# A change to a kernel

A Trainium2 kernel in raw Bass. Each change is traced through the code before it is run; then its result is given, and at the end why.

## The inputs

From the reference program:

~~~python
D_MODEL = 1024
BATCH = 1
SEQ = 256
DEPTH = 2
HEAD_DIM = 64
A_WIDTH = D_MODEL // 2
A_HEADS = A_WIDTH // HEAD_DIM
DILATED_BRANCHES = ((128, 1), (512, 4), (2048, 16))
BLOCK = 128
B_WIDTH = D_MODEL // 2
B_GROUPS = 4
B_GROUP_CH = B_WIDTH // B_GROUPS
CHUNK = 128
C_WIDTH = D_MODEL // 2
CONV_WIDTH = 31
D_WIDTH = D_MODEL // 2
D_HEADS = D_WIDTH // HEAD_DIM
N_BUCKETS = 32
MAX_DISTANCE = 2048
N_GROUPS = 4
EXPERTS_PER_GROUP = 4
N_EXPERTS = N_GROUPS * EXPERTS_PER_GROUP
EXPERT_TOP_K = 2
D_EXPERT = D_MODEL // 2
EPS = 1e-6
NEG = -1e30
N_EVEN = (DEPTH + 1) // 2
N_ODD = DEPTH // 2
DEPTH_2 = 1
GRID_W = 64
D_A = D_MODEL
A_BLOCKS = 16
A_BW = D_A // A_BLOCKS
CONV_W = 4
RG_C = 8.0
N_HEADS = 16
D_B = N_HEADS * HEAD_DIM
WIN_R = 8
WIN_C = 16
IN_SPLITS = (D_A, D_A, D_B, D_B, D_B, D_B, D_MODEL, D_MODEL)
IN_COLS = sum(IN_SPLITS)
_drawn_inputs = setup_inputs
def setup_inputs(seed=0):
    out = dict(first_inputs(seed))
    for name, value in second_inputs(seed + 1).items():
        if name != "x":
            out[name + "_2"] = value
    return out
def setup_inputs(seed=0):
    import zlib
    import numpy as np
    out = dict(_drawn_inputs(seed))
    spreads = {}
    factors = {'ev_gmlp_ln_g': 3.842,
     'ev_gmlp_ln_b': 8.0,
     'ev_b_s': 2.827,
     'od_b_dw': 7.937,
     'od_conv_ln_g': 2.678,
     'od_conv_ln_b': 8.0,
     'moe_b_group': 8.0,
     'moe_b_router': 8.0,
     'g_pre_2': 3.391,
     'b_r_f_2': 50.764,
     'b_i_f_2': 29.635,
     'b_r_b_2': 59.419,
     'b_i_b_2': 29.833,
     'rpb_2': 8.0,
     'g_final_2': 8.53,
     'conv_b_2': 4.234}
    for name, (base, spread) in spreads.items():
        noise = np.random.default_rng([zlib.crc32(name.encode()), seed]).standard_normal(out[name].shape)
        drawn = base * np.exp(spread * noise) if base else spread * noise
        out[name] = __import__('jax').numpy.asarray(drawn.astype(out[name].dtype))
    for name, factor in factors.items():
        out[name] = (out[name] * factor).astype(out[name].dtype)
    return out
~~~

## The kernel

This version passes the check below. Parts that the changes do not touch are left out, as marked.

~~~python
from contextlib import ExitStack
import numpy as np
import concourse.bass as bass
from concourse import mybir
F32 = mybir.dt.float32
BF16 = mybir.dt.bfloat16
I32 = mybir.dt.int32
ALU = mybir.AluOpType
ACT = mybir.ActivationFunctionType
AX = mybir.AxisListType.X
P = 128
D = 1024
KT = D // P
S = 256
# ... lines 15 to 35 left out
K_ID, K_GE, K_LT, K_ONE, K_NEG, K_NAM, K_IOTA, K_W = 0, 128, 256, 384, 512, 640, 704, 832
# ... lines 37 to 92 left out
def program(nc, a, out):
    ctx = ExitStack()
    with ctx:
        named = {}
        def sem(name):
            if name not in named:
                named[name] = ctx.enter_context(nc.semaphore(name))
            return named[name]
# ... lines 101 to 125 left out
        ps = [ctx.enter_context(nc.psum_tensor(f"bank{n}", [P, 512], F32)) for n in range(8)]
# ... lines 127 to 194 left out
        ident = kc[:, K_ID:K_ID + P]
        ge = kc[:, K_GE:K_GE + P]
        lt = kc[:, K_LT:K_LT + P]
        ones = kc[:, K_ONE:K_ONE + P]
# ... lines 199 to 306 left out
        def _(sp):
# ... lines 308 to 351 left out
        def _(pe):
# ... lines 353 to 392 left out
                if t:
                    mm.then_inc(unit_done if b else bank_full[k0], 1)
            def quarter_by_token(name, lhs, q):
                b, part = divmod(q, 2)
                if q == 0:
                    held[name] = weights()
                k0 = bank_of(name, b)
                for k in range(4 * part, 4 * part + 4):
                    mm = pe.matmul(ps[k0][:, :], lhs[:, k, b * P:(b + 1) * P], held[name][:, k, :],
                                   start=(k == 0), stop=(k == KT - 1))
                if part:
                    mm.then_inc(unit_done if b else bank_full[k0], 1)
            def by_token(name, lhs, middle=lambda: None, order=range(KT), arrived=lambda b, k: None):
                w = weights()
                for b in range(TT):
                    if b:
                        middle()
                    k0 = bank_of(name, b)
                    for i, k in enumerate(order):
                        arrived(b, k)
                        mm = pe.matmul(ps[k0][:, :], lhs[:, k, b * P:(b + 1) * P], w[:, k, :],
                                       start=(i == 0), stop=(i == KT - 1))
                    mm.then_inc(unit_done if b else bank_full[k0], 1)
            def group_main(group, parts=range(4)):
                bank, side = group_bank(group), group // 6
                for r in parts:
                    if r == 0 and group in (0, 6):
                        pe.wait_ge(sem("setup_ready"), 4 if group else 1)
                    elif r == 0:
                        pe.wait_ge(sem("ada_ready"), 4 * group)
                    w = weights(2048)
                    for k in (2 * r, 2 * r + 1):
                        for g in range(4):
                            mm = pe.matmul(bank[32 * g:32 * g + 32, :], c_rep[:, side, k, :],
                                           w[:, k % 2, 512 * g:512 * g + 512], start=(k == 0), stop=(k == KT - 1),
                                           tile_position=(0, 32 * g))
                    mm.then_inc(unit_done, 1)
            def group_whole(group, last):
                pe.wait_ge(sem("ada_ready"), 4 * group)
                pe.wait_ge(sem("modulation_summed"), summed_at(unit_of[f"ada{last}"]))
                part = sum_of(last)
                for g in range(4):
                    mm = pe.matmul(group_bank(group)[32 * g:32 * g + 32, :], ones[:, 0:32],
# ... lines 436 to 441 stand in the diff
                for c in range(4):
                    mm = pe.matmul(ps[4][:, 4 * c:4 * c + 4], part[:, c * P:(c + 1) * P], one_of_32,
                                   start=True, stop=True)
                mm.then_inc(sem("ada_cols_full"), 1)
            def last_columns():
                pe.wait_ge(sem("ada_ready"), 28)
                for n in (28, 29):
                    pe.wait_ge(sem("modulation_summed"), summed_at(unit_of[f"ada{n}"]))
                    part = sum_of(n)
                    for c in range(4):
                        o = 4 * (n - 28) + c
                        mm = pe.matmul(ps[4][:, o:o + 1], part[:, c * P:(c + 1) * P], ones[:, 0:1],
                                       start=True, stop=True)
                mm.then_inc(sem("ada_cols_full"), 1)
            def gate_row(name, b):
                if b == 0:
                    pe.wait_ge(sem("diag_ready"), "BD".index(name[-1]) + 1)
                k0 = bank_of(name, b)
                pe.matmul(ps[k0][:, :], ones, gate_diag[:, b * 512:(b + 1) * 512], start=True, stop=True)\
                  .then_inc(bank_full[k0], 1)
            def turn_x():
                pe.wait_ge(sem("xn_ready_act"), 1)
                pe.wait_ge(sem("xn_ready_dve"), 1)
                for b in range(4):
                    for k in (2 * b, 2 * b + 1):
                        for t in range(TT):
                            o = (k % 2) * S + t * P
                            mm = pe.transpose(ps[b][:, o:o + P], xn[:, t, k * P:(k + 1) * P], ident)
                    mm.then_inc(sem("turned"), 1)
            def turn_half(r, t, part):
                for k in range(4 * part, 4 * part + 4):
                    mm = pe.transpose(turned_bank(r, t, part)[:, k % 4 * P:k % 4 * P + P],
                                      xn[:, t, k * P:(k + 1) * P], ident)
                return mm
            def turn_tile(r, t):
                no = r - 1
                pe.wait_ge(sem("xn_dve"), 2 * no + t + 1)
                if t == 1:
                    pe.wait_ge(sem("xn_act"), no + 1)
                for part in range(2):
                    turn_half(r, t, part).then_inc(sem("tile_turned"), 1)
            def state_there(r):
                def arrived(k):
                    if r == 0:
                        engine, n = ("dve" if k % 4 >= 2 else "act"), 2 * (k // 4) + (k % 2 if k else 1)
                    else:
                        engine, n = ("act", k) if k < 4 else ("dve", k - 4)
                    pe.wait_ge(sem(f"hT_{engine}"), 4 * r + n + 1)
                return arrived
            def turn_rows(which, blocks):
                rows_wait(pe, which)
                for n, rows in blocks:
                    mm = pe.transpose(ps[5][:, n * P:n * P + rows], stage[0:rows, n, :], ident[0:rows, 0:rows])
                mm.then_inc(sem("cv_full"), 1)
            pe.wait_ge(sem("kc_loaded"), 16)
            turn_rows("urgent", ((0, P),))
            group_main(0, (0,))
            pe.wait_ge(sem("onehot_loaded"), 32)
            pe.wait_ge(sem("constants_ready"), 1)
            pe.matmul(ps[7][0:8, 0:384], rel_ext[0:64, :], onehot[0:64, :], start=True, stop=True)\
              .then_inc(sem("setup_full"), 1)
# ... lines 503 to 508 stand in the diff
            mm.then_inc(sem("setup_full"), 1)
# ... lines 510 to 515 stand in the diff
                ks, qs = ([v[64 * half:64 * half + 64, p, :] for half in range(2)] for v in (kT, qT))
                for half in range(2):
                    pe.matmul(ps[6 + half][:, 0:S], qs[half][:, P:S], ks[half], start=True, stop=True)
                for half in range(2):
                    pe.matmul(ps[6 + half][:, S:S + P], qs[half][:, 0:P], ks[half][:, 0:P], start=True, stop=True)\
                      .then_inc(sem("scores_full"), 1)
            def stick_scores(p):
                pe.wait_ge(sem("o_taken"), 8 if p < 3 else 10)
                banks = [stick_bank(2 * p + half) for half in range(2)]
                ks, qs = ([v[64 * half:64 * half + 64, p, :] for half in range(2)] for v in (kT, qT))
                for half in range(2):
                    pe.matmul(banks[half][:, 0:S], ks[half][:, 0:P], qs[half], start=True, stop=True)
                for half in range(2):
                    pe.matmul(banks[half][:, S:S + P], ks[half][:, P:S], qs[half][:, P:S], start=False, stop=True,
                              skip_group_check=True).then_inc(sem("scores_full"), 1)
            def stick_sums(p):
                for h in (2 * p, 2 * p + 1):
                    pe.wait_ge(sem("probs_ready"), 8 + h + 1)
                    sp_h, bank = sp_sb[:, h % 4, :], stick_bank(h)
                    pe.matmul(bank[:, 0:S], neg_ge, sp_h[:, 0:S], start=False, stop=True, skip_group_check=True)
                    pe.matmul(bank[:, S:S + P], neg_ge, sp_h[:, S:S + P], start=False, stop=True,
                              skip_group_check=True)
                    pe.matmul(bank[:, P:S], neg_ones, sp_h[:, S:S + P], start=False, stop=True,
                              skip_group_check=True).then_inc(sem("probsT_full"), 1)
            def stick_values(p):
                pe.wait_ge(sem("probsT_ready"), 8 + 2 * p + 2)
                bank = stick_bank(2 * p)
                outs = [bank[64 * half:64 * half + 64, 0:S] for half in range(2)]
                vs = [v_tok[:, :, 64 * (2 * p + half):64 * (2 * p + half) + 64] for half in range(2)]
                for half in range(2):
                    pe.matmul(outs[half], vs[half][:, 0, :], att_sb[:, half, 0:S], start=True, stop=True)
                for half in range(2):
                    mm = pe.matmul(outs[half][:, P:S], vs[half][:, 1, :], att_sb[:, half, S:S + P], start=False, stop=True,
                                   skip_group_check=True)
                mm.then_inc(sem("o_full"), 2)
            def pair_scores(p):
                if p:
                    pe.wait_ge(sem("max_ready"), 8 + 2 * p)
                for t in range(TT):
                    for half in range(2):
                        q, k = (v[64 * half:64 * half + 64, p % 4, :] for v in (qT, kT))
                        mm = pe.matmul(ps[6 + half][:, t * S:(t + 1) * S], q[:, t * P:(t + 1) * P], k,
                                       start=True, stop=True)
                        if t:
                            mm.then_inc(sem("scores_full"), 1)
            def turn_near(h):
# ... lines 562 to 567 left out
                for m, blk in enumerate((p[:, 0:P], p[:, S:S + P], p[:, P:S], p[:, S + P:2 * S])):
                    mm = pe.transpose(ps[5][:, m * P:(m + 1) * P], blk, ident)
                mm.then_inc(sem("probsT_full"), 1)
            def pair_values(p):
# ... lines 572 to 575 left out
                        c = 64 * (2 * p % 8 + half)
                        mm = pe.matmul(ps[4][64 * half:64 * half + 64, 0:S], v_tok[:, t, c:c + 64],
                                       near_prT[half][:, t * S:(t + 1) * S], start=(t == 0), stop=(t == TT - 1),
                                       skip_group_check=True)
                mm.then_inc(sem("o_full"), 2)
            def turn(h):
                pe.wait_ge(sem("probs_ready"), h + 1)
                if h % 2:
                    pe.wait_ge(sem("probsT_ready"), h)
                elif h:
                    pe.wait_ge(sem("o_taken"), h)
                p = pr[:, h % 2, :]
                for m, blk in enumerate((p[:, S:S + P], p[:, 0:P], p[:, P:S])):
                    mm = pe.transpose(ps[5][:, m * P:(m + 1) * P], blk, ident)
                mm.then_inc(sem("probsT_full"), 1)
            def values(p):
                pe.wait_ge(sem("probsT_ready"), 2 * p + 2)
                outs = [ps[5][64 * half:64 * half + 64, 0:S] for half in range(2)]
                vs = [v_tok[:, :, 64 * (2 * p + half):64 * (2 * p + half) + 64] for half in range(2)]
                for half in range(2):
                    pe.matmul(outs[half], vs[half][:, 0, :], dilated_prT[half][:, 0:S], start=True, stop=True)
                for half in range(2):
                    mm = pe.matmul(outs[half][:, P:S], vs[half][:, 1, :], dilated_prT[half][:, S:S + P], start=False,
                                   stop=True, skip_group_check=True)
                mm.then_inc(sem("o_full"), 2)
            def experts(layer):
                first = moe_start[layer]
                gate = ("gateB", "gateD")[layer]
                pe.wait_ge(sem("rw_loaded"), 16 * 7 * (layer + 1))
                group = ROUTED_GROUPS[layer]
                pe.wait_ge(sem("ada_ready"), 4 * group)
                for r in range(2):
                    for g in range(4):
                        state_there(2 * layer + 1)(4 * r + g)
                        mm = pe.matmul(ps[4][32 * g:32 * g + 32, 0:S], rw[:, 4 * r + g, :], hT[:, 4 * r + g, :],
                                       start=(r == 0), stop=(r == 1), tile_position=(0, 32 * g))
                mm.then_inc(sem("routing_sums_full"), 1)
                gate_row(gate, 0)
                pe.wait_ge(sem("constants_ready"), 2 * layer + 2)
                pe.wait_ge(sem("routed"), 4 * layer + 1)
                for t in range(TT):
                    mm = pe.matmul(ps[4][:, S + 20 * t:S + 20 * t + 20], logit_parts[:, t * P:(t + 1) * P], sel,
                                   start=True, stop=True)
                mm.then_inc(sem("routing_sums_full"), 1)
# ... lines 620 to 625 stand in the diff
                pe.matmul(ps[4][:, 400:416], ones, mask[:, 0, :], start=True, stop=False)
                pe.matmul(ps[4][:, 400:416], lt, mask[:, 1, :], start=False, stop=True)
                pe.matmul(ps[4][:, 416:432], ones, mask[:, 0, :], start=True, stop=False)
                pe.matmul(ps[4][:, 416:432], ones, mask[:, 1, :], start=False, stop=True)\
                  .then_inc(sem("routing_sums_full"), 1)
                group_main(group, (3,))
                def left_over():
                    pe.wait_ge(sem("ada_part_taken"), copied_at(group))
                    pe.wait_ge(sem("routed"), 4 * layer + 4)
                    pe.matmul(ps[5][:, 480:512], ones, rt[:, 576:608], start=True, stop=True)\
                      .then_inc(sem("over_full"), 1)
                def clear_sums():
                    taken(pe, gate)
                    pe.wait_ge(sem("constants_ready"), 2 * layer + 3)
                    zero = hidT[:, 0:2, :].rearrange("p a b -> p (a b)").bitcast(BF16)
                    for b in range(4):
                        mm = pe.matmul(ps[b][:, :], zero[:, 0:P], zero, start=True, stop=True, skip_group_check=True)
                def landed(m, j):
                    n = first + m
                    pe.wait_ge(loaded[n % RING], (j + (n // RING + 1)) * 16)
                done = PAIRS * layer
                def gather(j):
                    pe.wait_ge(sem("pick_ready"), j + (done + 1))
                    for b in range(2):
                        for k in range(4 * b, 4 * b + 4):
                            for t in range(TT):
                                mm = pe.matmul(ps[6 + b][:, (k % 4) * P:(k % 4 + 1) * P],
                                               xn[:, t, k * P:(k + 1) * P], pick[:, t, :],
                                               start=(t == 0), stop=(t == TT - 1))
                        mm.then_inc(sem("gather_full"), 1)
                def by_split(what, which, emit, order, ahead=None, first_uneven=None):
                    name = {n: f"{what}_{n}_of_{layer}" for n in ("rare", 1, 3, 2, "done")}
                    def usual():
                        with nc.body(name[2], valid_engines=[pe.engine]):
                            emit(2)
                            leaves = pe.br(name["done"])
                            if ahead is not None:
                                leaves.branch_hint(ahead)
                    def uneven(n):
                        with nc.body(name[n], valid_engines=[pe.engine]):
                            if n == 1 and first_uneven is not None:
                                here = first_uneven
                            else:
                                here = pe.mark_branch_hint_location()
# ... lines 670 to 683 left out
                def chunks(bank, lhs, k, m0, cut, n, start, stop):
                    s0 = (first + m0) % RING
                    for g in range(CHUNKS):
                        col, e = CHUNK * g, int(g >= n)
                        mm = pe.matmul(bank[col:col + CHUNK, :], lhs[:, k, col:col + CHUNK], ring[:, (s0 + e) % RING, cut],
                                       start=start, stop=stop, tile_position=(0, col))
                    return mm
                def gate_up(j, n):
                    pe.wait_ge(sem("x_cur_act"), j + (done + 1))
                    for bank, m0 in ((4, 0), (5, 2)):
                        landed(m0, j)
                        landed(m0 + 1, j)
                        for k in range(KT):
                            if bank == 4 and k == 4:
                                pe.wait_ge(sem("x_cur_dve"), j + (done + 1))
                            mm = chunks(ps[bank], x_cur, k, m0, slice(k * 512, k * 512 + 512), n,
# ... lines 700 to 714 left out
                def turn_hid(j):
                    pe.wait_ge(sem("hid_ready"), j + (done + 1))
                    for f in range(4):
                        mm = pe.transpose(ps[4][:, f * P:(f + 1) * P], hid.rearrange("p (a f) -> p f a", f=4)[:, f, :],
                                          ident)
                    mm.then_inc(sem("hidT_full"), 1)
                def turn_weights(j):
                    pe.wait_ge(sem("pick_g_ready"), j + (done + 1))
                    for t in range(TT):
                        mm = pe.transpose(ps[5][:, t * P:(t + 1) * P], pick_g[:, t, :], ident)
                    mm.then_inc(sem("gT_full"), 1)
                    pe.wait_ge(sem("late_ready"), layer + 1)
                    pe.reg_load(split_reg, split[0:1, layer, bass.ds(j + 1, 1)])
                    landed(4, j)
                    landed(5, j)
                    with pe.If(j < PAIRS - 1):
                        pe.wait_ge(sem("x_cur_act"), j + (done + 2))
                        pe.wait_ge(sem("x_cur_dve"), j + (done + 2))
                def down(j, n):
                    pe.wait_ge(sem("hidT_ready"), j + (done + 1))
                    for half in range(2):
                        for f in range(4):
                            mm = chunks(ps[6 + half], hidT, f, 4,
                                        slice(f * D + half * 512, f * D + half * 512 + 512), n,
                                        f == 0, f == 3)
                        if half == 0:
                            mm.then_inc(sem("down_full"), 1)
                        else:
                            mm.then_inc(unit_done, 2)
                clear_sums()
                pe.wait_ge(sem("pick_ready"), done + 1)
                pe.reg_load(split_reg, split[0:1, layer, 0:1])
                gather(0)
                left_over()
                with pe.Fori(0, PAIRS) as j:
                    which = pe.snap(split_reg)
                    pe.reg_alu(uneven_reg, split_reg, 1, ALU.bitwise_and)
                    ahead = pe.mark_branch_hint_location(uneven_reg)
                    later = []
                    by_split("gate_up", which, lambda n: gate_up(j, n), "usual first", ahead)
                    with pe.If(j > 0):
                        results(j - 1)
                    with pe.If(j < PAIRS - 1):
                        gather(j + 1)
                    turn_hid(j)
                    with pe.If(j > 0):
                        scatter(j - 1)
                    turn_weights(j)
                    by_split("down", which, lambda n: down(j, n), "usual first")
                    pe.wait_ge(sem("g_cur_ready"), j + (done + 1))
                group_columns(group)
                results(PAIRS - 1)
                scatter(PAIRS - 1)
                unit[0] = first + 6 * PAIRS
# ... lines 769 to 774 stand in the diff
                with nc.body(f"late_pe{layer}", valid_engines=[pe.engine]):
                    left_over_tokens(layer)
                nc.switch_bb(f"on_pe{layer}")
            def left_over_tokens(layer):
                r = 2 * layer + 2
                pe.wait_ge(sem("x_half"), 4 * r)
                pe.wait_ge(sem("ada_ready"), 4 * ROUTED_GROUPS[layer] + 4)
                late_experts(layer)
                pe.wait_ge(sem(f"late_xn{layer}"), 1)
                for t in range(TT):
                    for part in range(2):
                        mm = turn_half(r, t, part)
                mm.then_inc(sem(f"late_turned{layer}"), 1)
                pe.br(f"on_pe{layer}")
            def late_experts(layer):
                with pe.Fori(0, LATE) as j:
                    there = pe.value_load(late[0:1, layer, 0, bass.ds(j, 1)], min_val=0, max_val=1)
                    with pe.If(there > 0):
                        for m, w in enumerate(o_w[:2]):
                            pe.wait_ge(sem(f"o_loaded{layer}{m}"), j * 16 + 16)
                            wv = w.rearrange("p (k c) -> p k c", c=512)
                            for c in range(4):
                                for k in range(KT):
                                    mm = pe.matmul(ps[2 * m + c // 2][:, (c % 2) * S:(c % 2) * S + S],
                                                   wv[:, k, c * P:(c + 1) * P], hT[:, k, :],
                                                   start=(k == 0), stop=(k == KT - 1))
                        mm.then_inc(sem(f"o_hid_full{layer}"), 1)
                        pe.wait_ge(sem(f"o_hid_ready{layer}"), j + 1)
                        pe.wait_ge(sem(f"o_loaded{layer}2"), j * 16 + 16)
                        wv = o_w[2].rearrange("p (f c) -> p f c", c=D)
                        for t in range(TT):
                            for half in range(2):
                                for f in range(4):
                                    mm = pe.matmul(ps[4 + 2 * t + half][:, :], o_hidT[:, f, t * P:(t + 1) * P],
                                                   wv[:, f, half * 512:(half + 1) * 512],
                                                   start=(f == 0), stop=(f == 3))
                        mm.then_inc(sem(f"o_y_full{layer}"), 1)
                        pe.wait_ge(sem(f"o_y_taken{layer}"), j + 1)
            by_channel("ev0", hT, arrived=state_there(0))
            pe.wait_ge(sem("cv_ready"), 2)
            turn_rows("taps", ((2, 124), (3, 32)))
            by_channel("ev1", hT)
            def first_dilated():
                for name in ("ev0", "ev1"):
# ... lines 819 to 870 left out
            def mixed_products(r, near_there, far_sem, far_count, group):
# ... lines 872 to 875 left out
                def product(bank, tokens, w, start, done):
                    for k in range(4):
                        mm = pe.matmul(ps[bank][:, :], tokens[:, k, :], w[:, k, :], start=(start and k == 0), stop=(k == 3),
# ... lines 879 to 909 left out
            def late_products():
                near, far = slice(4, 8), slice(0, 4)
                def product(bank, tokens, w, start, done, by=1):
                    for k in range(4):
                        mm = pe.matmul(bank[:, :], tokens[:, k, :], w[:, k, :], start=(start and k == 0), stop=(k == 3),
# ... lines 915 to 949 left out
            def first_scores():
# ... lines 951 to 956 left out
                for ct in range(4):
                    mm = pe.matmul(ps[4][:, S:2 * S], ones, cacc[:, ct, :], start=(ct == 0), stop=(ct == 3))
# ... lines 959 to 968 left out
            for ct in range(4):
                mm = pe.matmul(ps[2][:, S:2 * S], ones, csq[:, ct, :], start=(ct == 0), stop=(ct == 3))
# ... lines 971 to 1048 left out
            def output_products():
                first_cols, last_cols = weights(), weights()
                def product(bank, tokens, w, start=True):
                    for k in range(4):
                        mm = pe.matmul(bank[:, :], tokens[:, k, :], w[:, k, :], start=(start and k == 0), stop=(k == 3),
# ... lines 1054 to 1074 left out
        def _(act):
# ... lines 1076 to 1083 left out
            act.preload_act_table(ACT.Silu)
            def cond(n, c0):
                return act.activation(c_rep[:, n, :, :], bc(cv[:, c0:c0 + KT].unsqueeze(2), [P, KT, 32]), ACT.Silu)
# ... lines 1087 to 1193 left out
            def softplus_log(h):
                b = h % 4
                act.wait_ge(sem("abs_ready"), h + 1)
                step(act.activation(e_sb[:, b, :], e_sb[:, b, :], ACT.Exp))
                step.wait()
                act.activation(e_sb[:, b, :], e_sb[:, b, :], ACT.Ln, bias=1.0).then_inc(sem("log_ready"), 1)
# ... lines 1200 to 1203 left out
            def stick_out(p):
                act.wait_ge(sem("o_full"), 8 + 2 * p + 2)
                act.copy(oT[:, 4 + p, :], stick_bank(2 * p)[:, 0:S]).then_inc(sem("o_taken"), 2)
# ... lines 1207 to 1213 left out
            def pair_out(p):
                act.wait_ge(sem("o_full"), 16 + 2 * p + 2)
                act.copy(oT[:, p, :], ps[4][:, 0:S]).then_inc(sem("o_taken"), 2)
            def dilated_out(p):
                act.wait_ge(sem("o_full"), 2 * p + 2)
                act.copy(oT[:, p, :], ps[5][:, 0:S]).then_inc(sem("o_taken"), 2)
            def early_diagonals(name):
                n = "BD".index(name[-1])
                c0 = (40, 88)[n]
                act.wait_ge(sem("ada_ready"), (12, 24)[n])
                for k in range(KT):
                    ins = act.activation(gate_diag[:, k * P:(k + 1) * P], ident, ACT.Copy,
# ... lines 1226 to 1230 left out
            def experts(layer):
# ... lines 1232 to 1249 left out
                def pair(j, last=False):
                    act.wait_ge(unit_done, j * 6 + done_at(first + 1))
                    act.activation(silu_g, ps[4][:, :], ACT.Silu).then_inc(sem("silu_ready"), 1)
# ... lines 1253 to 1265 left out
            def late_experts(layer):
                with act.Fori(0, LATE) as j:
                    there = act.value_load(late[0:1, layer, 0, bass.ds(j, 1)], min_val=0, max_val=1)
                    with act.If(there > 0):
                        act.wait_ge(sem(f"o_hid_full{layer}"), j + 1)
                        for b in range(2):
                            ins = act.activation(o_silu[:, 2 * b:2 * b + 2, :],
                                                 ps[b][:, :].rearrange("p (a b) -> p a b", b=S), ACT.Silu)
                        ins.then_inc(sem(f"o_silu_ready{layer}"), 1)
            def left_over_tokens(layer):
                act.preload_act_table(ACT.Silu)
                late_experts(layer)
                act.preload_act_table(ACT.Sqrt)
# ... lines 1279 to 1321 left out
                    group_copy(1)
                    root(small[:, MV + 4:MV + 6], "ms_ready", "root_ready", 2)
                if p == 2:
                    both("ev3", uT, ACT.Gelu_apprx_tanh)
            def routed_norm(r):
                no = r - 1
                act.preload_act_table(ACT.Sqrt)
                halves = ((0, 1), (0, 0), (1, 0)) if r == 1 else ((1, 0), (0, 0), (0, 1))
                for n, (t, h) in enumerate(halves):
                    act.wait_ge(sem("x_half"), 4 * no + n + 1)
                    square_half(t, h, mix_squares)
                    if (t, h) == (0, r // 2):
                        act.wait_ge(sem("x_sum"), 4 * no + n + 1)
                        tile_root(0, no, sq(0, h))
                act.wait_ge(sem("x_half"), 4 * no + 4)
                square_half(1, 1, mix_squares)
                act.wait_ge(sem("x_sum"), 4 * no + 4)
                tile_root(1, no, sq(1, 1))
                second_tile(r)
                for t in range(TT):
                    tile_out(r, t)
                act.preload_act_table(ACT.Exp)
            act.wait_ge(sem("gmlp_ready"), 2)
            early_diagonals("gateB")
            routed_norm(1)
            experts(0)
            act.preload_act_table(ACT.Sqrt)
            some = late_flag(0)
            state_norm(2)
            go_on(0, some)
            for t in range(TT):
                tile_out(2, t)
            both("od0", aT)
            both("od1", glT, ACT.Tanh, 0.5)
            act.preload_act_table_set("natural_log_exp_and_others")
            both("od2", qT, scale=0.125)
            group_copy(4)
            both("od3", kT)
            group_copy(5)
            for h in range(3):
                softplus_log(h)
            take("od4", 0, v_tok[:, 0, :])
            softplus_log(3)
            take("od4", 1, v_tok[:, 1, :])
# ... lines 1366 to 1385 stand in the diff
                                     bias=cv[:, CV_LNB + ct:CV_LNB + ct + 1], scale=cv[:, CV_LNG + ct:CV_LNG + ct + 1])
            ins.then_inc(sem("conv_ready"), 1)
            early_diagonals("gateD")
            routed_norm(3)
            act.dma_start(fn_bc, a["final_norm_g"].partition_broadcast(P)).then_inc(sem("last_gains_loaded"), 16)
            experts(1)
            act.preload_act_table(ACT.Sqrt)
            some = late_flag(1)
            state_norm(4)
            go_on(1, some)
            for t in range(TT):
                tile_out(4, t)
            root(small[:, RSTD:RSTD + 2], "ms_ready", "root_ready", 4)
            for i, name in enumerate(("in0", "in1")):
                for b in range(2):
                    c = 4 * i + 2 * b
                    take(name, b, xa_raw[:, c:c + 2, 2:2 + S])
            both("in4", qT, scale=0.125)
            both("in6", kT)
            tokens("in8", v_tok)
            def half_tanh(name, dst, signal=None):
                for b in range(2):
                    if signal is None:
                        take(name, b, dst[:, 2 * b:2 * b + 2, :], ACT.Tanh, 0.5)
                        continue
                    src, _ = full_at(act, name, b)
                    act.activation(dst[:, 2 * b:2 * b + 2, :], src[:, :].rearrange("p (a b) -> p a b", b=S),
                                   ACT.Tanh, scale=0.5).then_inc(sem(signal), 1)
            def recurrence(ct, way):
                n = 2 * ct + way
                act.wait_ge(sem("rg_gates_full"), 2 * ct + 2)
                if ct:
                    act.wait_ge(sem("rg_scanned"), n - 1)
                t, t_i = rg_t[way], rg_ti[way]
                hr, hi = 16 + 16 * way + ct, 24 + 16 * way + ct
                step(act.activation(t, ps[4][:, way * S:way * S + S], ACT.Tanh, scale=0.5, bias=rgc[:, hr:hr + 1]))
                act.activation(t_i, ps[5][:, way * S:way * S + S], ACT.Tanh, scale=0.5, bias=rgc[:, hi:hi + 1])\
                   .then_inc(sem("rg_gates_taken"), 1)
                step.wait()
                c = 8 * way + ct
                step(act.activation(rg_decay[way], t, ACT.Exp, scale=rgt[:, c:c + 1], bias=rgt[:, c:c + 1]))
                step(act.activation(t, t, ACT.Tanh, scale=rgc[:, c:c + 1], bias=rgc[:, c:c + 1]))
            def recurrence_roots():
                step.wait()
                for way in range(2):
                    act.activation(rg_root[way], rg_t[way], ACT.Sqrt).then_inc(sem("rg_root_ready"), 1)
            def evict(name):
# ... lines 1433 to 1446 left out
                if name == "in9":
                    act.wait_ge(sem("o_full"), 16 + 8)
# ... lines 1449 to 1485 left out
            act.preload_act_table(ACT.Sqrt)
# ... lines 1487 to 1502 left out
        def _(dve):
# ... lines 1504 to 1520 left out
                dve.wait_ge(sem("ada_ready"), (4, 10, 16, 22, 28)[r])
# ... lines 1522 to 1676 left out
                   .then_inc(sem("ada_ready"), 4)
# ... lines 1678 to 1680 left out
                   .then_inc(sem("ada_ready"), 2)
# ... lines 1682 to 1717 left out
            def score_max(kind, ahead=0):
# ... lines 1719 to 1723 left out
                bank, p = ps[6 + n % 2], pr[:, n % 2, :]
# ... lines 1725 to 1736 left out
                for m, (cut, n_row, bias) in enumerate(both):
                    step(ttr(by_row(p[:, cut], n_row), by_row(bank[:, cut], n_row), bias, ALU.add, ALU.max, -3e38,
# ... lines 1739 to 1788 left out
            def late_list(layer):
# ... lines 1790 to 1792 left out
                step(dve.tensor_tensor_scan(place, ones[:, 0:EXPERTS], has, 0.0, ALU.mult, ALU.add))
# ... lines 1794 to 2134 left out
            def times_gate_row(tmp, bank, half, read, count):
                dve.tensor_tensor(tmp, bank[:, :], gate_bc[:, half * 512:half * 512 + 512], ALU.mult).then_inc(read, 1)
# ... lines 2137 to 2144 left out
            def routing_constants():
                step(dve.tensor_tensor(sel, ident[:, 0:20], ident[:, 32:52], ALU.add))
                for g in (2, 3):
                    step.wait()
                    ins = dve.tensor_tensor(sel, sel, ident[:, 32 * g:32 * g + 20], ALU.add)
# ... lines 2150 to 2192 left out
            def routed_norm(r, beside_products):
# ... lines 2194 to 2201 left out
                bank = ps[2 * (n % 2)]
                step(dve.tensor_tensor(t0, bank[:, :], gate_bc[:, 512:1024], ALU.mult))
                times_gate_row(t1, bank, 0, sem("product_added"), 2 + 1)
# ... lines 2205 to 2357 left out
            dve.wait_ge(sem("ada_ready"), 30)
# ... lines 2359 to 2452 left out
            def add_product(t, h, bank, done=False):
                dve.wait_ge(sem("product_added"), n_added[0])
                v = half_of(x, t, h)
                ins = dve.tensor_tensor(v, v, bank[:, :], ALU.add)
# ... lines 2457 to 2535 left out
        def _(pool):
            step = Steps(pool, "pool_steps")
            sent = Steps(pool, "pool_sent", 16)
            def load_router(layer):
                with nc.allow_non_contiguous_dma(reason="rows of four logits"):
                    srcs = [a["moe_w_group"][layer]] + [a["moe_w_router"][layer, g] for g in range(4)]
                    for n, src in enumerate(srcs):
                        pool.dma_start(rw[:, :, 4 * n:4 * n + 4], src.rearrange("(p k) g -> p k g", p=P))\
                           .then_inc(sem("rw_loaded"), 16)
                pool.dma_start(rb[:, 0:4], a["moe_b_group"][layer].partition_broadcast(P))\
                   .then_inc(sem("rw_loaded"), 16)
                pool.dma_start(rb[:, 4:20], a["moe_b_router"][layer].rearrange("g e -> (g e)").partition_broadcast(P))\
                   .then_inc(sem("rw_loaded"), 16)
# ... lines 2549 to 2562 left out
            load_router(0)
            def affine_by_row(layer):
                r = 2 * layer + 1
                pool.wait_ge(sem("ada_ready"), (12, 24)[layer])
# ... lines 2567 to 2591 left out
                    which = late[0:1, layer, 1, bass.ds(j, 1)] if not isinstance(j, int) else late[0:1, layer, 1, 0:1]
                    expert = pool.value_load(which, min_val=0, max_val=EXPERTS - 1)
                    for m, w in enumerate((a["moe_w_gate"], a["moe_w_up"], a["moe_w_down"])):
                        order = "e (k p) c -> p (e k) c" if m == 2 else "e (p k) c -> p (e k) c"
                        src = w[layer][bass.ds(expert, 1)].rearrange(order, p=P)
                        pool.dma_start(o_w[m].rearrange("p (k c) -> p k c", c=src.shape[2]), src)\
                            .then_inc(sem(f"o_loaded{layer}{m}"), 16)
                there = pool.value_load(late[0:1, layer, 0, 0:1], min_val=0, max_val=1)
                with pool.If(there > 0):
                    load(0)
                with pool.Fori(1, LATE) as j:
                    there = pool.value_load(late[0:1, layer, 0, bass.ds(j, 1)], min_val=0, max_val=1)
                    with pool.If(there > 0):
                        pool.wait_ge(sem(f"o_y_taken{layer}"), j)
                        load(j)
            def load_bias(pair):
                with nc.allow_non_contiguous_dma(reason="one row per query"):
                    for half, h in ((0, 0), (0, 1), (1, 0), (1, 1)):
                        src = bass.AP(rpb_dram.tensor, (2 * pair + h) * 7 * P + (1 - half) * P + 1,
                                      [[1, GRID], [P, 6], [1, GRID]])
                        dst = bias_n[64 * half:64 * half + 64, pair % 2, h, :].rearrange("p (i c) -> p i c", c=GRID)
                        pool.dma_start(dst, src).then_inc(sem(f"bias_n_loaded{pair % 2}"), 16)
            def load_gates(ct):
                for s_, name in enumerate(("w_r_f_2", "w_i_f_2", "w_r_b_2", "w_i_b_2")):
                    for half in range(2):
                        p0 = 64 * (half if s_ % 2 == 0 else 1 - half)
                        pool.dma_start(rg_w[p0:p0 + 64, ct % 2, s_, :], a[name][0, 2 * ct + half])\
                            .then_inc(sem(f"rg_w_loaded{ct % 2}"), 16)
            def turn_channels(ct):
                for p0 in (0, 64):
                    pool.dma_start(xc_turned[p0:p0 + 64, ct % 2, :], xc[64 - p0:P - p0, ct, :])\
                        .then_inc(sem(f"xc_turned_loaded{ct % 2}"), 16)
            pool.wait_ge(sem("ada_ready"), 8)
            broadcast_gate(0, mod[:, 16:24])
            affine_by_row(0)
            pool.wait_ge(sem("ada_ready"), 12)
            step(pool.memset(rpb_pad[0:16, :, :], 0.0))
            step.wait()
            with nc.allow_non_contiguous_dma(reason="short rows"):
                sent(pool.dma_start(rpb_pad[0:16, :, 48:79], a["rpb_2"][0, :, 4:11, :]))
            sent.wait()
            turned_row = bass.AP(rpb_pad.tensor, rpb_pad.offset + P - 1, [[rpb_pad.ap[0][0], 16], [P, 7], [-1, P]])
            step(pool.tensor_copy(rpb_back[0:16, :, :], turned_row))
            step.wait()
# ... lines 2636 to 2643 stand in the diff
                load_bias(n)
                load_gates(n)
            affine_by_row(1)
            overflow(1)
            pool.wait_ge(sem("xc_ready"), 1)
            for n in range(2):
                turn_channels(n)
            pool.wait_ge(sem("half_gate_ready"), 1)
            broadcast_gate(2, half_gate[:, :])
            for h in range(12):
                if h % 2 == 0:
                    pool.wait_ge(sem("max_ready"), 8 + h + 2)
                    load_bias(h // 2 + 2)
                if h < KT - 2:
                    pool.wait_ge(sem("rg_gates_full"), 2 * h + 2)
                    load_gates(h + 2)
                    turn_channels(h + 2)
_INS = ["x", "c", "rel_bias", "norm1_g", "norm2_g", "w_ada", "b_ada", "ev_w_in", "ev_w_out", "ev_gmlp_ln_g",
        "ev_gmlp_ln_b", "ev_w_s", "ev_b_s", "od_w_in", "od_w_out", "od_w_dw", "od_b_dw", "od_conv_ln_g",
        "od_conv_ln_b", "moe_w_group", "moe_b_group", "moe_w_router", "moe_b_router", "moe_w_gate", "moe_w_up",
        "moe_w_down", "final_norm_g", "c_2", "g_pre_2", "w_c_2", "b_c_2", "w_in_2", "conv_w_2", "conv_b_2",
        "w_r_f_2", "b_r_f_2", "w_i_f_2", "b_i_f_2", "lam_f_2", "w_r_b_2", "b_r_b_2", "w_i_b_2", "b_i_b_2",
        "lam_b_2", "rpb_2", "w_pa_2", "w_pb_2", "w_o_2", "g_final_2"]
def kernel(**inputs):
    import concourse.bacc as bacc
    from concourse.bass_utils import run_bass_kernel_spmd
    nc = bacc.Bacc("TRN2", target_bir_lowering=False, num_devices=1)
    main, early, onehot = tables()
    arrays = {name: np.ascontiguousarray(inputs[name]) for name in _INS}
    arrays |= {"k_main": main, "k_early": early, "k_onehot": onehot}
    sent, aps = {}, {}
    for name, v in arrays.items():
        sent[f"in_{name}"] = v
        aps[name] = nc.dram_tensor(f"in_{name}", v.shape, mybir.dt.from_np(v.dtype), kind="ExternalInput").ap()
    out = nc.dram_tensor("out_0", (1, S, D), F32, kind="ExternalOutput").ap()
    program(nc, aps, out)
    r = run_bass_kernel_spmd(nc, [sent], core_ids=[0])
    return r.results[0]["out_0"]
~~~

## The check

Each version is built for the chip and then run in the instruction-level simulator with its race detector on. The run must end, and the outputs must be finite and agree with the reference within bounds. A version can fail by a data race, a semaphore race, a deadlock, NaN or inf, wrong values, a read of memory that it has not written, or a refusal by the build. The simulator fills memory that was never written with NaN and refuses most reads of bytes that still belong to an earlier tile.

## Change 1, to the kernel above

~~~diff
--- before.py
+++ after.py
@@ -436,6 +436,9 @@
                                    part[:, 512 * g:512 * g + 512], start=True, stop=True, tile_position=(0, 32 * g))
                 mm.then_inc(sem("group_whole"), 1)
             one_of_32 = ident.rearrange("p (g r) -> p r g", r=32)[:, 0, :]
+            def keep_going(times, bank=4):
+                for _ in range(times):
+                    pe.matmul(ps[bank][:, 384:512], ones, ident, start=True, stop=True)
             def group_columns(group):
                 part = group_part(group)
                 pe.wait_ge(sem("ada_part_taken"), copied_at(group))
@@ -503,6 +506,7 @@
             group_main(0, (1,))
             turn_rows("norms", ((1, 116),))
             group_main(0, (2,))
+            keep_going(6, 6)
             pe.wait_ge(sem("ws_loaded"), 16)
             for g in range(4):
                 mm = pe.transpose(ps[6][:, g * P:(g + 1) * P], ws_raw[:, g, :], ident)
@@ -510,6 +514,7 @@
             turn_x()
             group_main(0, (3,))
             group_columns(0)
+            keep_going(6, 7)
             def scores(p):
                 if p:
                     pe.wait_ge(sem("max_ready"), 2 * p)
@@ -620,6 +625,7 @@
                 gate_row(gate, 1)
                 group_main(group, (2,))
                 pe.addr_align(256, 1, 0)
+                keep_going(6, 7)
                 pe.wait_ge(sem("routed"), 4 * layer + 3)
                 mask = rt[:, 512:512 + 32].rearrange("p (t e) -> p t e", e=EXPERTS)
                 pe.matmul(ps[4][:, 384:400], lt, mask[:, 0, :], start=True, stop=True)
@@ -769,6 +775,7 @@
             def state_turned(layer):
                 r = 2 * layer + 2
                 pe.addr_align(256, 0, 0)
+                keep_going((5, 13)[layer])
                 for t in range(TT):
                     turn_tile(r, t)
                 pe.br_cond(pe.snap(split_reg) > 0, f"late_pe{layer}", f"on_pe{layer}")
@@ -1366,20 +1373,25 @@
             act.wait_ge(sem("conv_steps"), 2)
             act.activation(csq[:, :, :], cacc[:, :, :], ACT.Square).then_inc(sem("conv_ready"), 1)
             for p in range(4):
+                if p == 3:
+                    act.wait_ge(sem("o_full"), 8 + 2 * 2 + 2)
                 for h in (2 * p, 2 * p + 1):
                     stick_exp(h)
                 if p < 2:
                     softplus_log(2 * p + 4)
-                stick_out(p)
+                if p == 1:
+                    softplus_log(7)
                 if p == 3:
-                    act.preload_act_table(ACT.Silu)
-                if p < 2:
-                    softplus_log(2 * p + 5)
-                if p == 2:
+                    stick_out(2)
                     act.wait_ge(sem("ms_ready"), 3)
                     step(act.activation(crs, crs, ACT.Ln))
                     step.wait()
                     act.activation(crs, crs, ACT.Exp, scale=-0.5).then_inc(sem("root_ready"), 1)
+                if p != 2:
+                    stick_out(p)
+                if p == 0:
+                    softplus_log(5)
+            act.preload_act_table(ACT.Silu)
             act.wait_ge(sem("conv_steps"), 3)
             for ct in range(4):
                 ins = act.activation(oT[:, ct, :], cacc[:, ct, :], ACT.Silu,
@@ -2636,8 +2648,8 @@
             pool.dma_start(rpb_dram, rpb_back[0:16, :, :]).then_inc(sem("rpb_sent"), 16)
             pool.wait_ge(sem("rpb_sent"), 16)
             pool.wait_ge(sem("rb_used"), 1)
+            load_router(1)
             overflow(0)
-            load_router(1)
             pool.wait_ge(sem("ada_ready"), 20)
             broadcast_gate(1, mod[:, 64:72])
             for n in range(2):
~~~

### Trace

1. The hunks, in order.
- PE: new `keep_going(times, bank=4)`, fp32 matmuls `ones` x `ident` into `ps[bank][:, 384:512]`, with no wait and no increment.
- PE: `keep_going(6, 6)` after `group_main(0, (2,))`, bank 6.
- PE: `keep_going(6, 7)` after `group_columns(0)`, bank 7.
- PE `experts`: `keep_going(6, 7)` before the wait on `routed` at `4*layer+3`, bank 7.
- PE `state_turned`: `keep_going((5, 13)[layer])`, bank 4.
- ACT stick loop: reordered `softplus_log`, `stick_out(2)`, the `crs` root and the Silu preload. It adds a wait on `o_full` at 14. Touches `e_sb`, `oT`, `log_ready`, `o_taken`, `root_ready`.
- Pool: `load_router(1)` moves ahead of `overflow(0)`. Touches `rw`, `rb`, `rw_loaded`.

2. Operands of `keep_going`. `ones` and `ident` are [128,128] slices of `kc`. The output is 128 fp32 columns inside one bank, written by PE. `pe.wait_ge(sem("kc_loaded"), 16)` opens the PE stream, before every call. The existing `pe.transpose(..., ident)` and `pe.matmul(..., ones, ...)` use the same slices on PE. The operands are legal and finite. The Trainium skill, "PSUM — Partial Sum Buffer", states that a first matmul clears the written-bits of the whole bank, and that two engines on one bank and quadrant collide even at disjoint columns. Each call therefore needs a free bank with no open accumulation group.

3. `keep_going(6, 6)`. Is bank 6 in use before it? The next lines are a wait on `ws_loaded`, which is a DMA count, and transposes into `ps[6][:, g*P:(g+1)*P]` for g = 0..3. These cover columns 0..511. That wait says nothing about readers of bank 6, so the bank must already be free at this point of the PE stream. The g = 3 transpose overwrites 384..511 later, and matmuls complete in program order. If `group_bank(0)` were bank 6, those transposes would destroy group 0's open sum, which still has `group_main(0, (3,))` to come. `group_bank` is left out, but the transposes show it is not bank 6. Closed by the transposes that follow.

4. `keep_going(6, 7)` at setup. Bank 7 was written by `pe.matmul(ps[7][0:8, 0:384], rel_ext..., onehot...)`, with `setup_full` at 1. Another engine copies it out, and the dummy covers quadrant 0 of the same bank. Is that copy ordered before the dummy? `group_main(0, (0,))` waits on `setup_ready` at 1, which comes before the rel matmul and orders nothing here. Between the matmul and the dummy, PE waits in `turn_x` on `xn_ready_act` and `xn_ready_dve`. It then waits in `group_columns(0)` on `ada_part_taken` at `copied_at(0)`, which follows the end of group 0. The copy is ordered if it precedes one of those increments on its engine's queue. The reader's lines are left out. If group 0 used bank 7, the `ada_part_taken` wait would put its copy ahead of the dummy. The printed lines show no unordered reader.

5. `keep_going(6, 7)` in `experts`. Open groups at this point: `group_main(group, (2,))` has run and part 3 follows. With `start=True`, the dummy would ruin that group if it sat in bank 7. `left_over` waits on `ada_part_taken` at `copied_at(group)` before writing `ps[5][:, 480:512]`, which marks bank 5 as the routed group's bank. `gather(0)` writes banks 6 and 7 before that wait, so the group cannot be in 7. The routing sums use bank 4.
Does a reader still hold bank 7? The candidates include `turned_bank` readers (`tile_out`), `gate_row` and DVE's earlier `score_max`, which reads `ps[6 + n % 2]`. PE has waited on `hT_act` and `hT_dve` for all k = 0..7 through `state_there(2*layer+1)`: n = 0..3 on each engine, up to `4*r+4`. That covers the copies out of the turned banks and what DVE read before them. `clear_sums` does `taken(pe, gate)` before zeroing banks 0..3, which ties the gate rows to those banks. `gather(0)` later overwrites 384..511 with `start=(t == 0)`. Closed by the `hT_` waits.

6. `keep_going` in `state_turned`, bank 4. The last writer is `group_columns(group)`, into `ps[4][:, 0:16]`, signalling `ada_cols_full`. DVE reads it and raises `ada_ready`. After it come `results(PAIRS-1)` and `scatter(PAIRS-1)`, then the dummy. `left_over_tokens` waits on `ada_ready` at `4*ROUTED_GROUPS[layer]+4` before `late_experts` writes bank 4, so the read of those columns needs ordering. The dummy has no such wait of its own. It is ordered if `results` or `scatter` wait on a DVE increment issued after the column read. Those bodies (lines 700 to 714), the DVE side and the call site of `state_turned` are left out. The last trip's `hidT` copy from bank 4 is covered by `down` waiting on `hidT_ready`. The column read stays open. It is a possible collision that the printed lines neither show nor exclude.

7. ACT loop, run by hand.
- p=0: exp 0,1; log 4; out 0; log 5.
- p=1: exp 2,3; log 6; log 7; out 1.
- p=2: exp 4,5.
- p=3: wait `o_full` at 14; exp 6,7; out 2; root; out 3.
Logs 4..7 keep their order. `o_taken` reaches 10, 12, 14, 16 in order.
Can log 7 ahead of out 1 deadlock? It waits on `abs_ready` at 8, which needs `stick_scores(3)`. That waits on `o_taken` at 10, given by out 0, already issued. No cycle.
`e_sb[:, 3]` is written for h = 7 by the engine that raises `abs_ready`, and that wait stays inside `softplus_log`.
Does exp 6,7 overwrite `att_sb` while `stick_values(2)` reads it? Formerly `stick_out(2)` carried the wait at `8+2*2+2 = 14`. The new `act.wait_ge(sem("o_full"), 8 + 2 * 2 + 2)` restores it. `stick_values(2)` needs `probsT_ready` at 14, from exp 4,5, so it can be met. `stick_values(3)` needs 16, from exp 7, and has no `o_taken` wait. Its bank `stick_bank(6)` held pair 3's scores, and out 2 reads `stick_bank(4)`. Since `stick_scores(3)` waits only for out 0, bank(6) reuses pair 0's bank and differs from pair 2's.
`root_ready` comes later, but still before the wait on `conv_steps` at 3. Exp 6,7 need `stick_sums(3)`. A cycle would need DVE to wait on `root_ready` before `probs_ready` at 16, and the DVE order is left out. The tables keep Exp and Ln together, and Silu loads after the last Exp.

8. Pool. `load_router(1)` still follows `pool.wait_ge(sem("rb_used"), 1)`, which guards `rb`. The routing that uses `rb` consumes logits from the matmuls that read `rw`, so `rw` is also free. `rw_loaded`: seven DMAs give 112, and PE waited for 112 before those matmuls. The second wait, 224, needs all fourteen. The head of `overflow` is left out, and any waits in it no longer precede the load. The `rb_used` wait carries the order.

9. Weighing. No fault is certain from the printed lines. The ACT reorder restores its one lost wait, and the router load stays behind `rb_used`. The riskiest new access is the bank 4 dummy of step 6, against DVE's read of `ps[4][:, 0:16]`. The line expected to close it is the wait inside `scatter(PAIRS - 1)`, if it has one, which precedes it on PE. The bank 7 dummy at setup comes next, behind the `ada_part_taken` wait in `group_columns(0)`. Should either order be missing, the failure would be a PSUM bank race. The forecast is a pass.

Verdict before the run: it passes the check (chance of passing: 62 in 100).

### Result

The version failed with a data race.

~~~text
PsumBankConflict: PSUM bank conflict (core 0): DVE READ(bank4) and the earlier PE WRITE(bank4) both use PSUM bank 4, partitions 0-31, and nothing orders them: the earlier instruction is PE instruction #1398 and engine DVE is only synchronized with PE instructions through #1393.
Prior Instruction I-1306 :  PE Matmult out=[dt.float32@bank4_set+384:[[512, 128], [1, 128]]] in=[dt.float32@kc_set:[[836, 128], [1, 128]], dt.float32@kc_set+384:[[836, 128], [1, 128]]] start_tensor_calc=True stop_tensor_calc=True tile_size=(128, 128) tile_position=(0, 0) 
Current Instruction I-5069 : DVE TensorTensor out=[dt.float32@mod_set+48:[[120, 128], [1, 16]]] in=[dt.float32@bank4_set:[[512, 128], [1, 4], [4, 4]], dt.float32@cv_set+48:[[400, 128], [1, 16]]] op=AluOpType.add  update:S[ada_ready]+=4
~~~

## Trying a fix

Step 6 found this fault: the earlier PE WRITE at `bank4_set+384`, #1398, is a `state_turned` dummy; I-5069 is DVE's sixteen-column read raising `ada_ready` by 4, with DVE synchronized through PE #1393. The dummies need a bank already free; a PE wait could likely stall on DVE's left-out order.

~~~diff
--- before.py
+++ after.py
@@ -776,5 +776,5 @@
                 r = 2 * layer + 2
                 pe.addr_align(256, 0, 0)
-                keep_going((5, 13)[layer])
+                keep_going((5, 13)[layer], 5)
                 for t in range(TT):
                     turn_tile(r, t)
~~~

Bank 4 is left alone, for both layers. Bank 5 last held `gT`; PE waits on `g_cur_ready` at the end of every trip, the same state in which the next `gate_up` overwrites that bank, so its readers are likely done. The routed group's copy was waited for in `left_over`. No count or wait changes, so no new deadlock. The risk is a bank 5 use inside the left-out `results` or `scatter`, or a fault later in the changed ACT or Pool order. Chance of passing: 77 in 100.

The patched version passed the check.

The run confirms that the program passes the check once the dummies leave bank 4; the patched version was not run on a chip. The patch cures the fault, adds no wait, and keeps all 5 and 13 dummies, so it gives up no part of the change. The stall feared from a PE wait was a guess at left-out DVE lines and was not tested. That bank 5 has no later reader also rests partly on left-out lines, as the forecast allowed. No other printed `keep_going` call writes bank 4.

## Why change 1 failed

The rule is in the message and in the Trainium skill, "PSUM — Partial Sum Buffer": two engines must be ordered per bank and quadrant, even at disjoint columns. The passing kernel had no dummy write here, and `left_over_tokens` waits on `ada_ready` at `4 * ROUTED_GROUPS[layer] + 4` before `late_experts` writes bank 4.

On a chip, an overlap in time raises `PSUM_COLLISION` (status 1004) and can corrupt the values read into `mod`.

The trace in hindsight. Step 6 named the right pair and noted "The dummy has no such wait of its own". Step 9 then leaned on unprinted code: "The line expected to close it is the wait inside `scatter(PAIRS - 1)`". It assumed, unchecked, that `scatter` waits on an increment and that DVE reads the columns before it. The message shows that no such order exists.

The printed code pointed the other way. The branch to `late_pe{layer}` comes after the dummy and after `turn_tile`, yet `left_over_tokens` still waits on `ada_ready` before `late_experts` writes bank 4. That wait would likely be idle if `scatter` already covered the read. With a printed unguarded write against an unseen guard, the forecast should have been a race.

The second suspect, `keep_going(6, 7)` at setup, remains in the patched version and the checker raised nothing there.

To carry over. When a filler matmul is added to PE with no wait, find the other engines' reads and writes of its PSUM bank in the quadrants that it writes, not only of its columns. Each must be ordered with the filler, by a PE wait that follows the access or by that engine's wait for the filler where the filler leaves the accessed data alone. If the existing code waits for an earlier access only later in the PE stream, and nothing else orders the two, treat the bank as still busy.
